# A change to a kernel

A Trainium2 kernel in raw Bass. Each change is traced through the code before it is run; then its result is given, and at the end why.

## The inputs

From the reference program:

~~~python
D_MODEL = 1024
BATCH = 1
SEQ = 512
DEPTH = 1
DEC_BATCH = 8
DEC_SEQ = 1
PAST_LEN = 4096
PAGE_SIZE = 128
CHUNK = 128
A_HEADS = 8
A_HEAD_DIM = D_MODEL // A_HEADS
A_WIDTH = A_HEADS * A_HEAD_DIM
B_HEAD_DIM = 64
B_HEADS = D_MODEL // B_HEAD_DIM
B_WIDTH = B_HEADS * B_HEAD_DIM
W_LORA = 64
A_LORA = 64
G_LORA = 128
SHIFT_WIDTH = 3 * B_WIDTH + W_LORA + A_LORA + G_LORA
OFF_U = 0
OFF_V = A_WIDTH
OFF_SHIFT = 2 * A_WIDTH
OFF_GATE_A = OFF_SHIFT + SHIFT_WIDTH
OFF_GATE_B = OFF_GATE_A + D_MODEL
IN_COLS = OFF_GATE_B + D_MODEL
N_GROUPS = 4
EXPERTS_PER_GROUP = 8
N_EXPERTS = N_GROUPS * EXPERTS_PER_GROUP
TOP_K = 2
D_EXPERT = 256
RMS_EPS = 1e-6
LN_EPS = 1e-5
GN_EPS = 64e-5
kernel_name = 'hybrid_sgu_rwkv7_hmoe_step'
~~~

The reference program's inputs, by name, type and shape:

~~~text
x_prompt: float32 [1, 512, 1024]
x_sample: float32 [8, 1, 1024]
state_wkv: float32 [1, 8, 16, 64, 64]
state_shift: float32 [1, 8, 3328]
norm_mix_w: float32 [1, 1024]
w_in: float32 [1, 1024, 7424]
sgu_ln_w: float32 [1, 8, 128]
sgu_ln_b: float32 [1, 8, 128]
sgu_w_s: float32 [1, 8, 128, 128]
sgu_b: float32 [1, 8, 128]
rwkv_mu: float32 [1, 3328]
w_lora_up: float32 [1, 64, 1024]
w_bias: float32 [1, 1024]
a_lora_up: float32 [1, 64, 1024]
a_bias: float32 [1, 1024]
g_lora_up: float32 [1, 128, 1024]
k_k: float32 [1, 1024]
k_a: float32 [1, 1024]
r_k: float32 [1, 16, 64]
lnx_w: float32 [1, 16, 64]
lnx_b: float32 [1, 16, 64]
proj_a: float32 [1, 1024, 1024]
proj_b: float32 [1, 1024, 1024]
w_out: float32 [1, 1024, 1024]
norm_ffn_w: float32 [1, 1024]
router_group: float32 [1, 1024, 4]
router_group_bias: float32 [1, 4]
router_expert: float32 [1, 1024, 32]
router_expert_bias: float32 [1, 32]
moe_w_gate: float32 [1, 32, 1024, 256]
moe_w_up: float32 [1, 32, 1024, 256]
moe_w_down: float32 [1, 32, 256, 1024]
norm_final_w: float32 [1024]
~~~

## The kernel

This version passes the check below. Parts that the changes do not touch are left out, as marked.

~~~python
import math
from collections import namedtuple
from contextlib import ExitStack
import concourse.bass as bass
from concourse import mybir
F32 = mybir.dt.float32
I32 = mybir.dt.int32
ALU = mybir.AluOpType
ACT = mybir.ActivationFunctionType
AX = mybir.AxisListType
P = 128
D = 1024
NK = D // P
TP = 512
TS = 8
T = TP + TS
TH = T // 2
NT = TP // P
HD = 64
NP = D // P
CH = 64
# ... lines 22 to 28 stand in the diff
NSH = SHIFT // P
OFF_GA = OFF_SHIFT + SHIFT
OFF_GB = OFF_GA + D
NE = 32
NG = 4
# ... lines 34 to 44 left out
VEC = {name: (n * NP, NSH if name == "rwkv_mu" else NP) for n, name in enumerate(VEC_NAMES)}
# ... lines 46 to 54 left out
    def __init__(self, eng, sem, base=0):
        self.eng, self.sem, self.n, self.base = eng, sem, 0, base
    def did(self, ins):
        ins.then_inc(self.sem, 1)
        self.n += 1
    def wait(self):
        self.eng.wait_ge(self.sem, self.base + self.n)
# ... lines 62 to 70 left out
        step.did(eng.scalar_tensor_tensor(out=t, in0=t, scalar=-0.5, in1=x, op0=ALU.mult, op1=ALU.mult))
        step.wait()
        step.did(eng.scalar_tensor_tensor(out=y, in0=t, scalar=1.5, in1=y, op0=ALU.add, op1=ALU.mult))
# ... lines 74 to 79 left out
    start, rows = VEC[name]
# ... lines 81 to 83 left out
    def sem(name):
        sems.append(nc.alloc_semaphore(name))
        return sems[-1]
# ... lines 87 to 92 left out
def constants(eng, m, step, s_ident, wide):
    def select(view, op, base, pattern, cm, fill):
        step.wait()
        step.did(eng.affine_select(out=view, in_=view, compare_op=op, fill=fill, base=base,
                                   pattern=pattern, channel_multiplier=cm))
    step.did(eng.memset(m.ident[:, :], 0.0))
    step.did(eng.memset(wide[:, :, :], 0.0))
# ... lines 100 to 103 left out
    select(m.ident[:, :], ALU.not_equal, 0, [[-1, P]], 1, 1.0)
# ... lines 105 to 110 left out
    for half in range(2):
        rows = m.causal[HD * half:HD * (half + 1), :]
        select(rows[:, 0:CH], ALU.is_gt, 0, [[1, CH]], -1, 0.0)
        select(rows[:, CH:P], ALU.is_ge, 0, [[1, CH]], -1, 0.0)
    for n, b in enumerate((1,) + LEVELS):
        above = n == 0
        part = wide[:, n, :].rearrange("p (a two b) -> p a two b", two=2, b=b)[:, :, 1 if above else 0, :]
        step.wait()
        step.did(eng.memset(part, 1.0))
        select(part, ALU.is_ge, 0 if above else -b, [[-2 * b, P // (2 * b)], [0, b]], 1, 0.0)
        select(part, ALU.is_ge, b - 1 if above else 2 * b - 1, [[2 * b, P // (2 * b)], [0, b]], -1, 0.0)
        select(wide[:, n, :], ALU.not_equal, 0, [[-1, P]], 1, 1.0)
# ... lines 123 to 130 stand in the diff
    step.did(eng.tensor_tensor(diff[:, TP:T], prev, cols[:, TP + 1:T + 1], ALU.subtract))
    step.wait()
    step.did(eng.scalar_tensor_tensor(out=out, in0=diff[:, :], scalar=mu, in1=cols[:, 1:T + 1],
                                      op0=ALU.mult, op1=ALU.add))
    step.wait()
def first_rows(eng, m, pair, own, sem):
    other = slice(HD, P) if own.start == 0 else slice(0, HD)
    which = own.start // HD
    first = m.cum[own, pair, 0:CH]
    then = m.cum[own, pair, 1:CH + 1]
    eng.tensor_tensor(m.bk[own, pair, own], m.br[own, pair, 0:CH], m.pi[own, pair, :], ALU.mult).then_inc(sem, 1)
    eng.tensor_tensor(m.bk[own, pair, other], m.k[own, pair, 0:CH], m.pi[own, pair, :], ALU.mult).then_inc(sem, 1)
    eng.tensor_tensor(m.L[own, pair, which, 0:CH], m.kk[own, pair, 0:CH], first, ALU.mult).then_inc(sem, 1)
    eng.tensor_tensor(m.L[own, pair, which, CH:P], m.r[own, pair, 0:CH], then, ALU.mult).then_inc(sem, 1)
# ... lines 145 to 156 left out
def head_blocks(m, h):
    v, u = m.w_uv[:, h % 2, 0], m.w_uv[:, h % 2, 1]
    low, high = slice(0, NK // 2), slice(NK // 2, NK)
# ... lines 160 to 169 left out
def state_update(eng, m, step, j):
    part = slice(8 * j, 8 * j + 8)
    over_i = lambda x: x.unsqueeze(1).to_broadcast([P, 8, HD])
    over_j = lambda x: x.unsqueeze(2).to_broadcast([P, 8, HD])
# ... lines 174 to 187 left out
def product(eng, bank, w, x, first=True, last=True):
# ... lines 189 to 194 left out
def rkv_blocks(m, w, s):
    low, high = w[:, s % SETS, 0:NK // 2, :], w[:, s % SETS, NK // 2:NK, :]
    half = NK // 2 * P
    as_block = lambda flat, at: flat[:, at:at + half].rearrange("p (k c) -> p k c", c=P)
    tail = (NP - 2) * T
    if s == RKV_SETS - 1:
        dead = w[:, (s - 2) % SETS, :, :].rearrange("p k c -> p (k c)")
        sums = [as_block(dead, n * half) for n in range(3)]
    elif s % 2 == 0:
        sums = [as_block(m.v_flat, tail), as_block(m.v_flat, tail + half), as_block(m.wide[2], tail)]
    else:
        sums = [as_block(m.kk_flat, tail), as_block(m.kk_flat, tail + half), as_block(m.wide[1], tail + half)]
    b12 = low[:, :, P:2 * P]
    return Blocks(low[:, :, 0:P], b12, high[:, :, 0:P], high[:, :, P:2 * P], b12, *sums)
def phase_inputs(nc, m, a):
    ctx, sb, ps, sem = open_phase(nc)
    with ctx:
        w = sb("rk_w", [P, SETS, NK, 2 * P])
        lw = m.sv[:, :, :].rearrange("p n c -> p (n c)")[:, 0:2 * P].rearrange("p (e c) -> p e c", e=2)
        cols = [[sb(f"rk_cols{n}{e}", [P, T + 1]) for e in range(2)] for n in range(2)]
        before = [sb(f"rk_before{e}", [P, T]) for e in range(2)]
# ... lines 216 to 224 left out
        half = sb("x_half", [P, NT + 1])
        x_tile = [m.wide[1][0:P, j * D:(j + 1) * D] for j in range(NT)] + [m.wide[2][0:TS, 0:D]]
        sq = m.wide[2][:, D:2 * D]
        rows = m.k_flat[:, 0:P]
        shift_rows = m.k_flat[0:SHIFT_ROWS, P:3 * P].rearrange("r (n c) -> r n c", n=2)
        wide = m.k_flat[:, 3 * P:(4 + len(LEVELS)) * P].rearrange("p (n c) -> p n c", c=P)
# ... lines 231 to 245 left out
        lo, hi = slice(0, HD), slice(HD, P)
        early, late = slice(1, 1 + TH), slice(1 + TH, 1 + T)
# ... lines 248 to 250 left out
        s_x = [sem(f"t_x{j}") for j in range(NT + 1)]
        s_vec, s_sq, s_ms, s_rstd, s_scaled, s_xt, s_xe, s_zero, s_table, s_vt, s_ve, s_shift, s_ident, s_const = \
            (sem("t_" + n) for n in ("vec", "sq", "ms", "rstd", "scaled", "xt", "xe", "zero", "table", "vt", "ve", "shift",
                                     "ident", "const"))
# ... lines 255 to 270 left out
        def _(eng):
            constants(eng, m, Steps(eng, s_const), s_ident, wide)
# ... lines 273 to 309 left out
        def _(eng):
            for j in range(NT):
                eng.dma_start(x_tile[j], a["x_prompt"][0, j * P:(j + 1) * P, :]).then_inc(s_x[j], 16)
            eng.dma_start(x_tile[NT], a["x_sample"][:, 0, :]).then_inc(s_x[NT], 16)
            for name in VEC_NAMES[NVEC_ACT:]:
                load_vec(eng, name)
            for n in range(2):
                at = OFF_SHIFT + 3 * D + n * P
                eng.dma_start(lora_w[:, n], w_cols(a["w_in"], slice(at, at + P))).then_inc(s_lora_w[n], 16)
            eng.dma_start(ws[:, :, :], a["sgu_w_s"][0].rearrange("h t s -> t h s")).then_inc(s_ws, 16)
            def load(s):
                first = OFF_SHIFT + RKV[s % 3] * D + s // 3 * 2 * P
                eng.dma_start(w[:, s % SETS], w_cols(a["w_in"], slice(first, first + 2 * P))).then_inc(s_w[s % SETS], 16)
# ... lines 323 to 340 left out
        def _(eng):
# ... lines 342 to 357 left out
            eng.transpose(psv[:, 0:NVEC], rows[0:NVEC, :], m.ident[0:NVEC, 0:NVEC]).then_inc(s_vt, 1)
# ... lines 359 to 447 left out
        def _(eng):
            eng.wait_ge(s_zero, 1)
            eng.activation(half[:, :], ms[:, :], ACT.Square).then_inc(s_table, 1)
# ... lines 451 to 454 left out
            for j in range(NT + 1):
                n = P if j < NT else TS
                eng.wait_ge(s_x[j], 16)
# ... lines 458 to 463 left out
            for j in range(2, NT):
                eng.activation(x_tile[j], x_tile[j], ACT.Copy, scale=rstd[:, j:j + 1]).then_inc(s_scaled_late, 1)
            def turned(s):
# ... lines 467 to 469 left out
                eng.activation(cols[s % 2][0][:, late], bank_x[:, 0:TH], ACT.Copy).then_inc(s_t1, 1)
            for n in range(2):
                eng.wait_ge(s_lp, n + 1)
                eng.activation(split(xcols[:, n, 1:T + 1]), halves(psl[n]), ACT.Copy).then_inc(s_le, 1)
# ... lines 474 to 476 left out
                if n == 0:
                    eng.activation(m.lora_in[0:HD, :], xs[0:HD, 0, :], ACT.Tanh).then_inc(s_lora, 1)
                    eng.activation(m.lora_in[HD:P, :], xs[HD:P, 0, :], ACT.Copy).then_inc(s_lora, 1)
# ... lines 480 to 492 left out
            def kept_sums(p):
                eng.wait_ge(s_bo, p + 1)
                eng.activation(split(ta[p % 2][:, :]), halves(psz), ACT.Copy).then_inc(s_bo_read, 1)
# ... lines 496 to 521 left out
            def shifted(s, e):
# ... lines 523 to 531 left out
                eng.activation(before[e][:, 1:TP], src[:, 1:TP], ACT.Copy, scale=mu).then_inc(s_before, 1)
            def first_block(s):
                eng.wait_ge(s_prod, 7 * s + 3)
                eng.activation(cols[s % 2][0][:, early], bank_x[:, 0:TH], ACT.Copy).then_inc(s_xf, 1)
# ... lines 536 to 571 left out
        def _(eng):
            def root(first, last):
                at = slice(first, last)
# ... lines 575 to 577 left out
                rsqrt(eng, Steps(eng, s_rstd, RSQRT_STEPS if first else 0), rstd[:, at], ms[:, at], half[:, at])
            def columns(at, j):
                n = P if j < NT else TS
                for h in range(2):
                    eng.wait_ge(s_xt, 2 * at + h + 1)
                    w = vec(m, "norm_mix_w")[:, 4 * h:4 * h + 4].unsqueeze(2).to_broadcast([P, 4, n])
# ... lines 584 to 616 left out
            step.did(eng.tensor_tensor(prev[:, :, :], m.shift_prev[:, 0:3 * NP, :],
                                       vec(m, "rwkv_mu")[:, 0:3 * NP].unsqueeze(2).to_broadcast([P, 3 * NP, TS]), ALU.mult))
# ... lines 619 to 639 left out
            def u2(s):
                a, b = cols[s % 2]
# ... lines 642 to 646 left out
            def u3(s):
                a, b = cols[s % 2]
                eng.wait_ge(s_prod, 7 * s + 4)
                eng.tensor_tensor(b[:, late], bank_y[:, 0:TH], a[:, late], ALU.add).then_inc(s_sum, 1)
            def c22(s):
                b = cols[s % 2][1]
# ... lines 653 to 655 left out
            def c21(s):
                a = cols[s % 2][0]
                eng.wait_ge(s_prod, 7 * s + 6)
                eng.tensor_tensor(a[:, late], bank_y[:, 0:TH], a[:, late], ALU.add).then_inc(s_sum, 1)
            def c12(s):
                b = cols[s % 2][1]
# ... lines 662 to 664 left out
            def mixed(s, e, out):
                c = at_row(s % 3, s // 3 * 2 + e)
                eng.wait_ge(s_before, 2 * s + e + 1)
                eng.scalar_tensor_tensor(out=out, in0=cols[s % 2][e][:, 1:T + 1], scalar=keep[:, c:c + 1], in1=before[e][:, :],
# ... lines 669 to 686 left out
            def products(p):
                eng.wait_ge(s_mixed, 2 * (p // 2 * 3 + 1) + p % 2 + 1)
                step.wait()
                for own, other in ((lo, hi), (hi, lo)):
                    last = eng.scalar_tensor_tensor(out=m.v[other, p, :], in0=m.r[own, p, :], scalar=vec(m, "r_k")[own, p:p + 1],
                                                    in1=m.k[own, p, :], op0=ALU.mult, op1=ALU.mult)
# ... lines 693 to 764 left out
def load_uv(eng, m, a, slot, h):
    for n, off in enumerate((OFF_V, 0)):
        eng.dma_start(m.w_uv[:, slot, n], w_cols(a["w_in"], slice(h * P + off, h * P + off + P))).then_inc(m.s_uv[slot], 16)
def phase_chunks(nc, m, a):
    ctx, sb, ps, sem = open_phase(nc)
    with ctx:
        pi, L, bk = m.pi, m.L, m.bk
        bkt = sb("ck_bkt", [P, NP, P])
        wv = sb("ck_wv", [P, NP, 2, HD])
# ... lines 774 to 780 stand in the diff
        sh = m.lora_in[0:3 * NSH, 0:3 * P].rearrange("r (n c) -> r n c", n=3)
        sto = m.kk_flat[0:HD, 0:NP * P].rearrange("i (n c) -> i n c", c=P)
        bank = [[m.psv[:, 0], m.psv[:, 1], ps("ck_b02", [P, 512]), ps("ck_b03", [P, 512])],
                [ps(f"ck_b1{n}", [P, 512]) for n in range(4)]]
        s_step, s_zero, s_px, s_pi, s_ar, s_bk, s_fin, s_sto, s_out = \
            (sem("k_" + n) for n in ("step", "zero", "px", "pi", "ar", "bk", "fin", "sto", "out"))
        s_lw, s_sv, s_sh, s_sv_e, s_sh_e, s_t2 = (sem("k_" + n) for n in ("lw", "sv", "sh", "sv_e", "sh_e", "t2"))
# ... lines 788 to 799 stand in the diff
        def b4(ap):
# ... lines 801 to 807 stand in the diff
                    yield n, g * GP + n, own, other
        def tokens(c):
            return slice(c * CH, (c + 1) * CH)
        def running(c, first, last):
            return m.cum[:, :, c * (CH + 1) + first:c * (CH + 1) + last]
# ... lines 813 to 824 left out
        def _(eng):
            def scores(c, g):
                b = bank[g]
                if c:
# ... lines 829 to 831 left out
                    eng.wait_ge(s_w_e[g], c * NL)
                for n in range(GP):
                    p = g * GP + n
                    for rows, which in ((lo, 0), (hi, 1)):
                        eng.matmul(b4(b[0])[rows, n, :], bk[rows, p, rows], L[rows, p, which, :], start=True, stop=True)
                    for rows, others, which in ((lo, hi, 0), (hi, lo, 1)):
                        last = eng.matmul(b4(b[1])[others, n, :], bk[rows, p, others], L[rows, p, which, :],
                                          start=True, stop=True)
                last.then_inc(s_eo[g], 1)
            def turn_x(c, g):
# ... lines 842 to 848 stand in the diff
                if c:
                    eng.wait_ge(s_st[g], c)
                elif g == 1:
                    eng.wait_ge(s_sh_e, 1)
                for n in range(GP):
                    p = g * GP + n
                    last = eng.transpose(b4(b[2])[:, n, :], bk[:, p, :], m.ident[:, :])
                last.then_inc(s_tk[g], 1)
            def turn_v(c, g):
# ... lines 858 to 860 left out
                elif g == 1:
                    eng.wait_ge(s_sv_e, 1)
                for n, p, own, other in heads(g):
                    last = eng.matmul(b64(b[3])[other, n, :], m.v[own, p, tokens(c)], m.ident[own, own], start=True, stop=True)
                last.then_inc(s_tb[g], 1)
            def level(c, lv):
                for g in range(G):
                    if lv == 0:
                        eng.wait_ge(s_z1[g], c + 1)
                        eng.wait_ge(s_lk[g], 2 * c + 2)
# ... lines 871 to 878 stand in the diff
                        old_rhs(c, g)
                    if lv == 3:
                        old_y(c, g)
# ... lines 882 to 901 stand in the diff
                    last = eng.matmul(b64(bank[g][0])[lo, n, :], L[:, p, 1, 0:CH], wv[:, p, 1, :], start=True, stop=True)
                last.then_inc(s_rhs[g], 1)
            def old_y(c, g):
                eng.wait_ge(s_rh_e[g], c * 2 + 1)
                for n in range(GP):
                    p = g * GP + n
                    eng.matmul(b64(bank[g][0], GP * HD)[lo, n, :], wv[:, p, 0, :], L[:, p, 0, CH:P], start=True, stop=True)
                    last = eng.matmul(b64(bank[g][0], GP * HD)[hi, n, :], wv[:, p, 1, :], L[:, p, 1, CH:P], start=True, stop=True)
                last.then_inc(s_ry[g], 1)
            def corrected(c, g):
                eng.wait_ge(s_rh_e[g], c * 2 + 2)
                eng.wait_ge(s_x_e[g], c * NL + NL)
                for n, p, own, other in heads(g):
                    last = eng.matmul(b64(bank[g][2])[own, n, :], X[other, p, :], rh[other, p, :], start=True, stop=True)
                last.then_inc(s_u[g], 1)
            def new_state(c, g):
                eng.wait_ge(s_u_e[g], c * 2 + 2)
                for n in range(GP):
                    p = g * GP + n
                    eng.matmul(b64(bank[g][2])[lo, n, :], bkt[:, p, 0:HD], wv[:, p, 0, :], start=True, stop=True)
                    last = eng.matmul(b64(bank[g][2])[hi, n, :], bkt[:, p, HD:P], wv[:, p, 1, :], start=True, stop=True)
                last.then_inc(s_s[g], 1)
            def new_y(c, g):
                mb = mbs[c % 2]
                for n in range(GP):
                    p = g * GP + n
                    eng.matmul(b64(bank[g][3])[lo, n, :], wv[lo, p, 0, :], mb[lo, p, CH:P], start=True, stop=True)
                    last = eng.matmul(b64(bank[g][3])[hi, n, :], wv[hi, p, 1, :], mb[hi, p, CH:P], start=True, stop=True)
                last.then_inc(s_y[g], 1)
            for n in range(3):
                last = eng.transpose(bank[1][2][0:3 * NSH, n * P:(n + 1) * P],
                                     m.shift_last[:, 3 * n:3 * n + 3, :].rearrange("p t c -> p (t c)"), m.ident[:, :])
# ... lines 934 to 937 left out
            for n in range(6):
                for rows in (lo, hi):
                    last = eng.matmul(bank[1][3][rows, n * HD:(n + 1) * HD],
                                      V[rows, n, :], m.ident[rows, rows], start=True, stop=True)
            last.then_inc(s_sv, 1)
            for c in range(NC):
                for g in range(G):
                    turn_x(c, g)
                for g in range(G):
                    turn_bk(c, g)
                for g in range(G):
                    turn_v(c, g)
                for lv in range(NL):
                    level(c, lv)
                if c + 1 < NC:
                    scores(c + 1, 0)
                for g in range(G):
# ... lines 955 to 957 left out
                for g in range(G):
                    new_state(c, g)
                for g in range(G):
                    new_y(c, g)
            for g in range(G):
                eng.wait_ge(s_st[g], NC)
                for n in range(GP):
                    last = eng.transpose(b4(bank[g][2])[0:HD, n, :], st[:, g * GP + n, :], m.ident[:, :])
# ... lines 966 to 972 left out
        def _(eng):
# ... lines 974 to 979 left out
            eng.activation(V[:, 1, :].rearrange("p (b n) -> p b n", b=TS), m.lw_sample[:, :, :].rearrange("p n b -> p b n"),
                           ACT.Exp).then_inc(s_lw, 1)
            for n, t in ((0, m.r), (2, m.k), (3, m.v), (4, m.kk), (5, m.br)):
                eng.activation(V[:, n, :].rearrange("p (b n) -> p b n", b=TS), t[:, :, TP:T].rearrange("p n b -> p b n"),
                               ACT.Copy).then_inc(s_lw, 1)
            eng.wait_ge(s_sh, 1)
            eng.activation(sh[:, :, :], bank[1][2][0:3 * NSH, 0:3 * P].rearrange("r (n c) -> r n c", n=3), ACT.Copy)\
               .then_inc(s_sh_e, 1)
            eng.wait_ge(s_sv, 1)
            eng.activation(m.sv[:, :, :], bank[1][3][:, 0:6 * HD].rearrange("p (n j) -> p n j", n=6), ACT.Copy)\
               .then_inc(s_sv_e, 1)
# ... lines 991 to 997 stand in the diff
                        eng.wait_ge(s_y[g], c)
                        eng.activation(wv[lo, grp(g), 0, :], st[lo, grp(g), :], ACT.Copy).then_inc(s_s0[g], 1)
                for g in range(G):
                    eng.wait_ge(s_tk[g], c + 1)
                    eng.activation(bkt[:, grp(g), :], b4(bank[g][2]), ACT.Copy).then_inc(s_bkt[g], 1)
                eng.wait_ge(s_tb[1], c + 1)
                eng.activation(wv[hi, grp(1), 0, :], b64(bank[1][3])[hi], ACT.Copy).then_inc(s_v_e[1], 1)
                eng.activation(wv[lo, grp(1), 1, :], b64(bank[1][3])[lo], ACT.Copy).then_inc(s_v_e[1], 1)
                for lv in range(NL):
# ... lines 1007 to 1020 stand in the diff
                        for g in range(G):
                            eng.wait_ge(s_ry[g], c + 1)
                            eng.activation(m.r[:, grp(g), tokens(c)], b64(bank[g][0], GP * HD), ACT.Copy).then_inc(s_rh_e[g], 1)
                for g in range(G):
                    eng.wait_ge(s_u[g], c + 1)
                    eng.activation(wv[lo, grp(g), 0, :], b64(bank[g][2])[lo], ACT.Copy).then_inc(s_u_e[g], 1)
            for g in range(G):
                eng.wait_ge(s_fin, g + 1)
                eng.activation(sto[:, grp(g), :], b4(bank[g][2])[0:HD], ACT.Copy).then_inc(s_sto, 1)
        @block.vector
        def _(eng):
            step = Steps(eng, s_step)
            def masked_n(c, g):
                eng.wait_ge(s_eo[g], c + 1)
                eng.tensor_tensor(mbs[c % 2][:, grp(g), :], b4(bank[g][0]),
                                  m.causal[:, :].unsqueeze(1).to_broadcast([P, GP, P]), ALU.mult).then_inc(s_mb[g], 1)
            def masked_k(c, g, rows, which):
                mask = m.causal[:, :].unsqueeze(1).to_broadcast([P, GP, P])
                eng.wait_ge(s_eo[g], c + 1)
                eng.tensor_tensor(L[rows, grp(g), which, :], b4(bank[g][1])[rows], mask[rows], ALU.mult).then_inc(s_lk[g], 1)
            def corrected(c, g):
                eng.wait_ge(s_u[g], c + 1)
                eng.tensor_copy(wv[hi, grp(g), 1, :], b64(bank[g][2])[hi]).then_inc(s_u_e[g], 1)
            def new_state(c, g):
# ... lines 1045 to 1047 left out
                step.did(eng.tensor_tensor(st[:, grp(g), :], b64(bank[g][2]), st[:, grp(g), :], ALU.add))
                step.wait()
                eng.tensor_tensor(st[:, grp(g), :], st[:, grp(g), :],
                                  running(c, CH, CH + 1)[:, grp(g), :].to_broadcast([P, GP, HD]), ALU.mult).then_inc(s_st[g], 1)
                y = m.r[:, grp(g), tokens(c)]
                eng.wait_ge(s_y[g], c + 1)
                eng.wait_ge(s_rh_e[g], c * 2 + 2)
                eng.tensor_tensor(y, b64(bank[g][3]), y, ALU.add).then_inc(s_y_e[g], 1)
            for g in range(G):
                masked_n(0, g)
            for g in range(G):
                masked_k(0, g, hi, 0)
                masked_k(0, g, lo, 1)
            eng.wait_ge(s_zero, 2)
            for c in range(NC):
                eng.wait_ge(s_tb[0], c + 1)
                eng.tensor_copy(wv[hi, grp(0), 0, :], b64(bank[0][3])[hi]).then_inc(s_v_e[0], 1)
# ... lines 1065 to 1076 stand in the diff
                        eng.wait_ge(s_rhs[1], c + 1)
                        a_rows(eng, c + 1, lo, 0)
                    if lv == 3 and c + 1 < NC:
                        eng.wait_ge(s_ry[0], c + 1)
                        eng.wait_ge(s_ry[1], c + 1)
# ... lines 1082 to 1085 left out
                for g in range(G):
# ... lines 1087 to 1090 left out
                for g in range(G):
# ... lines 1092 to 1096 left out
        def _(eng):
            def with_diagonal(c, g):
                eng.wait_ge(s_mb[g], c + 1)
                eng.tensor_tensor(nb[:, grp(g), :], mbs[c % 2][:, grp(g), 0:CH],
                                  m.ident2[:, :].unsqueeze(1).to_broadcast([P, GP, CH]), ALU.add).then_inc(s_nb[g], 1)
                eng.wait_ge(s_nb[g], c + 1)
# ... lines 1103 to 1109 stand in the diff
            for g in range(G):
                eng.sem_inc(s_s0[g], 2)
            for g in range(G):
                with_diagonal(0, g)
            for c in range(NC - 1):
                eng.wait_ge(s_pi, c + 1)
                eng.wait_ge(s_tb[0], c + 1)
                eng.wait_ge(s_tb[1], c + 1)
# ... lines 1118 to 1126 left out
                for g in range(G):
                    with_diagonal(c + 1, g)
                eng.wait_ge(s_x1[1], c + 2)
                for g in range(G):
                    eng.wait_ge(s_st[g], c + 1)
                    eng.wait_ge(s_y[g], c + 1)
                    eng.tensor_copy(wv[hi, grp(g), 1, :], st[hi, grp(g), :]).then_inc(s_s0[g], 1)
            for g in range(G):
# ... lines 1135 to 1142 left out
        def _(eng):
# ... lines 1144 to 1151 left out
            eng.wait_ge(s_sto, G)
# ... lines 1153 to 1155 left out
def phase_gating(nc, m, a):
    ctx, sb, ps, sem = open_phase(nc)
    with ctx:
# ... lines 1159 to 1180 left out
        kept = ps("uv_kept", [P, 512])
# ... lines 1182 to 1186 left out
        aa_kept, wr_kept = kept[:, 0:HD], kept[:, HD:2 * HD]
        part = lambda j: slice(8 * j, 8 * j + 8)
        over_i = lambda x: x.unsqueeze(1).to_broadcast([P, 8, HD])
        early, late = slice(0, TH), slice(TH, T)
# ... lines 1191 to 1219 left out
        def _(eng):
            def turn_v(h):
# ... lines 1222 to 1225 left out
                for c in range(NT):
                    eng.transpose(pst[:, c * P:(c + 1) * P], gv[:, h % 2, c * P:(c + 1) * P], m.ident[:, :])
                eng.transpose(psx[0:TS, 0:P], gv[:, h % 2, TP:T], m.ident[:, :]).then_inc(s_t, 1)
            def spatial(h):
# ... lines 1230 to 1234 left out
                eng.transpose(psw[:, 0:TS], vns[0:TS, h * P:(h + 1) * P], m.ident[0:TS, 0:TS]).then_inc(s_sp, 1)
# ... lines 1236 to 1290 left out
        def _(eng):
# ... lines 1292 to 1297 left out
            for h in range(NP + 1):
# ... lines 1299 to 1302 left out
                eng.activation(tile_a(h)[:, late], bank_x[:, 0:TH], ACT.Copy).then_inc(s_t1, 1)
# ... lines 1304 to 1312 left out
        def _(eng):
# ... lines 1314 to 1317 left out
            def state_begin():
# ... lines 1319 to 1322 left out
                do(eng.tensor_reduce(dot[:, :], dots[:, :, :], AX.X, ALU.add))
# ... lines 1324 to 1327 left out
            def state_sums(j):
                step.wait()
                step.did(eng.tensor_reduce(m.sa[:, part(j)], T1[:, 0], AX.X, ALU.add))
# ... lines 1331 to 1427 left out
def load_set(eng, m, a, i):
# ... lines 1429 to 1432 left out
    eng.dma_start(m.w_set[:, i % SETS], w_cols(src, slice(first, first + 2 * P))).then_inc(m.s_set[i % SETS], 16)
def phase_merge(nc, m, a):
    ctx, sb, ps, sem = open_phase(nc)
    with ctx:
# ... lines 1437 to 1468 left out
        def rows_of(i):
            kind, q = GATES_AHEAD[i]
            return gate_rows if kind == "gate" else a_rows if q < NP // 2 else b_rows
# ... lines 1472 to 1479 left out
        def _(eng):
            eng.dma_start(m.gf[:, :], a["norm_ffn_w"].partition_broadcast(P).rearrange("p l d -> p (l d)")).then_inc(m.s_rt, 16)
            for name, cols in (("group", slice(0, NG)), ("expert", slice(NG, NG + NE))):
                eng.dma_start(m.rt[:, :, cols], a["router_" + name][0].rearrange("(k p) c -> p k c", p=P)).then_inc(m.s_rt, 16)
# ... lines 1484 to 1589 left out
        def _(eng):
# ... lines 1591 to 1601 left out
            for i in range(1, n_sets):
# ... lines 1603 to 1610 left out
                eng.activation(dst[:, 0, late], bank_x[:, 0:TH], ACT.Copy).then_inc(s_t1, 1)
# ... lines 1612 to 1618 left out
                if p < NP:
# ... lines 1620 to 1622 left out
                    eng.activation(split(og[:, p % 3, :]), halves(psl), ACT.Copy).then_inc(s_og, 1)
                    eng.wait_ge(s_og, p + 1)
                    eng.activation(ogs[:, p, :], og[:, p % 3, TP:T], ACT.Copy).then_inc(s_ogs, 1)
# ... lines 1626 to 1814 left out
def load_gate_up(eng, m, a, x, expert, halved=False):
    for half, sem in enumerate(m.s_gate_up[x][:1 + halved]):
        rows = slice(half * NK // 2, (half + 1) * NK // 2) if halved else slice(0, NK)
# ... lines 1818 to 1827 left out
def phase_tail(nc, m, a):
    ctx, sb, ps, sem = open_phase(nc)
    NTT = NT + 1
    NL = NG + NE
    with ctx:
# ... lines 1833 to 1840 left out
        half = sb("tl_half", [P, NTT])
# ... lines 1842 to 1919 left out
        s_x = [sem(f"o_in{j}") for j in range(NTT)]
# ... lines 1921 to 1939 left out
        at = {j: i for i, j in enumerate(order)}
# ... lines 1941 to 1951 left out
        def _(eng):
            for j in range(NT):
                eng.dma_start(x2w[:, j, :], a["x_prompt"][0, j * P:(j + 1) * P, :]).then_inc(s_x[j], 16)
            eng.dma_start(x2s[0:TS, :], a["x_sample"][:, 0, :]).then_inc(s_x[NT], 16)
# ... lines 1956 to 2012 left out
        def _(eng):
# ... lines 2014 to 2025 left out
            for t in (oh, rk, top, logits, member, pg):
                eng.memset(t[tuple([slice(None)] * len(t.shape))], 0.0).then_inc(s_io, 1)
# ... lines 2028 to 2069 left out
        def _(eng):
# ... lines 2071 to 2212 left out
            def turn_h(out):
                eng.transpose(psh[:, 0:P], sg[:, out, :], m.ident[:, :]).then_inc(s_ht, 1)
# ... lines 2215 to 2281 left out
            def kept(ps2, j):
# ... lines 2283 to 2304 left out
        def _(eng):
# ... lines 2306 to 2316 left out
            def evacuate(j, half, s_from, s_to):
# ... lines 2318 to 2320 left out
                eng.activation(xnT[:, j % 2, 4 * half:4 * half + 4, :], psT[:, half, :].rearrange("p (k t) -> p k t", t=P),
                               ACT.Copy).then_inc(s_to, 1)
# ... lines 2323 to 2342 left out
            def rows(at):
                eng.activation(xgT[:, at, 0:4, :], psT[:, 0, :].rearrange("p (k s) -> p k s", s=P), ACT.Copy).then_inc(s_xgT, 1)
# ... lines 2345 to 2347 left out
            eng.activation(yo[:, 0, :], psA[:, 0, :], ACT.Copy).then_inc(s_first, 1)
            eng.wait_ge(s_first_t, 1)
            to = xgT[:, 0, :, 0:CAP].rearrange("p (h q) s -> p q h s", h=2)
            for b in range(2):
                eng.activation(to[:, 2 * b:2 * b + 2], psT[:, b, 0:2 * P].rearrange("p (q h s) -> p q h s", q=2, h=2),
                               ACT.Copy).then_inc(s_xgT, 1)
# ... lines 2354 to 2360 left out
            def hidden(out):
                eng.activation(hT[:, out, :, :], psh[:, 0:P].rearrange("p (k s) -> p k s", s=CAP), ACT.Copy).then_inc(s_hte, 1)
# ... lines 2363 to 2402 left out
            def scale_final(i, nth):
                eng.wait_ge(s_gain, nth)
                eng.wait_ge(s_root, i + 1)
                eng.activation(gained[final[i]], gained[final[i]], ACT.Copy, scale=rstd[0:size[final[i]], i:i + 1]).then_inc(s_rows, 1)
# ... lines 2407 to 2416 left out
        def _(eng):
# ... lines 2418 to 2424 left out
            def add(j):
                eng.wait_ge(s_x[j], 16)
# ... lines 2427 to 2439 left out
            def stats(first, last):
                cols = slice(first, last)
# ... lines 2442 to 2449 left out
            def choose(group):
# ... lines 2451 to 2460 left out
                w32, b4, b32, most = trial[:, 0:count, :], q4[:, 0:count, :], marks[:, 0:count, :], mx[:, 0:count]
# ... lines 2462 to 2554 left out
            eng.tensor_tensor(gx[:, :, :], logits[:, :, 0:NG], pg[:, :].unsqueeze(2).to_broadcast([P, NTT, NG]), ALU.subtract)\
               .then_inc(s_d, 1)
            eng.tensor_tensor(top[:, 1, :], top[:, 1, :], top[:, 0, :], ALU.subtract).then_inc(s_e, 1)
            for h, rows in enumerate(halves_of):
# ... lines 2559 to 2576 left out
            def weights():
                eng.wait_ge(s_exp, 2)
                do(eng.tensor_reduce(pg[:, :], gx[:, :, :], AX.X, ALU.add))
# ... lines 2580 to 2582 left out
            def extras():
# ... lines 2584 to 2589 left out
                do(eng.tensor_tensor(past, end[:, :].unsqueeze(1).to_broadcast([P, EXTRA, NE]),
                                     nth[:, :].unsqueeze(2).to_broadcast([P, EXTRA, NE]), ALU.is_le))
                do(eng.tensor_reduce(owner[:, :], past, AX.X, ALU.add))
# ... lines 2593 to 2595 left out
            def overflow_lists():
# ... lines 2597 to 2600 left out
                do(eng.tensor_tensor(work, oh[:, :, :, :], late[:, :].unsqueeze(1).unsqueeze(1).to_broadcast([P, 2, NTT, NE]), ALU.mult))
                do(eng.tensor_reduce(lates[:, :, :], work, AX.X, ALU.add))
# ... lines 2603 to 2608 left out
                do(eng.tensor_tensor(flags, nth[:, :].unsqueeze(1).unsqueeze(1).to_broadcast(lists16),
                                     lates[:, :, :].unsqueeze(3).to_broadcast(lists16), ALU.is_equal))
                do(eng.tensor_tensor(at_list_x[:, :, :, 0:EXTRA], flags, val[:, :, :].unsqueeze(3).to_broadcast(lists16), ALU.mult))
                for c in range(2):
                    do(eng.tensor_tensor(flags[:, c], flags[:, c], rstd[:, :].unsqueeze(2).to_broadcast([P, NTT, EXTRA]), ALU.mult))
                slots64 = [P, 2, NTT, CAP]
                do(eng.tensor_tensor(at_slot_x, slots.unsqueeze(1).unsqueeze(1).to_broadcast(slots64),
                                     spot[:, :, :].unsqueeze(3).to_broadcast(slots64), ALU.is_equal))
                eng.sem_inc(s_over, 1)
            def extra_indices():
# ... lines 2619 to 2621 left out
                for h, rows in enumerate(halves_of):
# ... lines 2623 to 2629 left out
            def diagonals():
                eng.wait_ge(s_gu, NE - 4)
                for d, j in enumerate((0, 1, 2)):
                    for c in range(2):
                        step.did(eng.tensor_scalar(diag[:, d, c, :], m.ident[:, :], m.weight[:, c, at[j]:at[j] + 1], None, ALU.mult))
# ... lines 2635 to 2690 left out
            def root(i):
                y, x, t = rstd[:, i:i + 1], fms[:, i:i + 1], half[:, i:i + 1]
# ... lines 2693 to 2723 left out
def build(nc, a):
# ... lines 2725 to 2733 left out
    whole, sb = scope()
    with whole:
# ... lines 2736 to 2746 left out
        m.s_gate_up = [[whole.enter_context(nc.semaphore(f"s_gate_up{x}{half}")) for half in range(2)] for x in range(SLOTS)]
        m.s_down = [whole.enter_context(nc.semaphore(f"s_down{x}")) for x in range(DOWNS)]
        m.ident, m.below, m.ones = (sb(n, [P, P]) for n in ("ident", "below", "ones"))
# ... lines 2750 to 2753 left out
        wide = m.wide = [sb(n, [P, NK * T]) for n in ("xT", "bonus_all", "r_all")]
        m.xT, m.bonus, m.r = (t.rearrange("p (k t) -> p k t", t=T) for t in wide)
        m.wgu = [t[:, 0:NK * 2 * DE].rearrange("p (n k f) -> p n k f", n=2, f=DE) for t in wide]
        spare = sb("spare", [P, NP * NC * (CH + 1)])
        m.w_hi = spare[:, 0:NK // 2 * D]
        mixer, sb = scope()
# ... lines 2760 to 2766 stand in the diff
            m.lw_sample = sb("lw_sample", [P, NP, TS])
            m.lora_in = sb("lora_in", [P, T])
            m.gate_in = sb("gate_in", [P, T])
            m.sv = sb("sv", [P, 6, HD])
# ... lines 2771 to 2810 left out
        late, sb = scope()
        with late:
            m.wd = [sb(f"wd{x}", [P, DE // P, D]) for x in range(3)]
            both = sb("w_expert3", [P, 6 * D])
            m.wgu.append(both[:, 0:4 * D].rearrange("p (n k f) -> p n k f", n=2, f=DE))
            m.wd.append(both[:, 4 * D:6 * D].rearrange("p (k c) -> p k c", c=D))
# ... lines 2817 to 2834 left out
~~~

## The check

Each version is built for the chip and then run in the instruction-level simulator with its race detector on. The run must end, and the outputs must be finite and agree with the reference within bounds. A version can fail by a data race, a semaphore race, a deadlock, NaN or inf, wrong values, a read of memory that it has not written, or a refusal by the build. The simulator fills memory that was never written with NaN and refuses most reads of bytes that still belong to an earlier tile. The race detector takes semaphore waits and drains, with what follows from them, as order. Queue order serves between TensorE's matmuls and transposes, except in the row-tile case below; on another engine it does not order a compute instruction's write after an earlier compute instruction's read, whatever the distance. It also counts as data races, when nothing orders them, two engines on one PSUM bank and 32-partition quadrant, reads included; two matmuls from different row tiles of one tiling mode into one bank and quadrant; and two Pool instructions in which different Q7 cores both read or both write the same 16 partitions, the cores being counted from each operand's start partition. A wait on an engine's compute instruction covers its earlier compute instructions. Most reads of SBUF or PSUM bytes last written under another tensor's name are refused, padding included.

## Change 1, to the kernel above

~~~diff
--- before.py
+++ after.py
@@ -22,7 +22,8 @@
 NC = TP // CH
 G = 2
 GP = NP // G
-LEVELS = (2, 4, 8, 16, 32)
+LEVELS = (2, 4, 8, 16)
+BL = 32
 OFF_V = D
 OFF_SHIFT = 2 * D
 SHIFT = 3 * D + 256
@@ -123,8 +124,12 @@
     step.wait()
     for half in range(2):
         own = slice(HD * half, HD * (half + 1))
-        step.did(eng.tensor_copy(m.levels[own, :, :], wide[own, :, own]))
+        step.did(eng.tensor_copy(m.singles[own, :], wide[own, 0, own]))
         step.did(eng.tensor_copy(m.ident2[own, :], m.ident[own, own]))
+    step.wait()
+    for quarter in range(4):
+        own = slice(BL * quarter, BL * (quarter + 1))
+        step.did(eng.tensor_copy(m.levels[own, :, :], wide[own, 1:, own]))
     step.wait()
 def shift_mix(eng, step, m, cols, diff, out, mu, prev):
     step.did(eng.tensor_tensor(diff[:, 0:TP], cols[:, 0:TP], cols[:, 1:TP + 1], ALU.subtract))
@@ -774,7 +779,7 @@
         mbs = [sb(f"ck_mb{n}", [P, NP, P]) for n in range(2)]
         nb = sb("ck_nb", [P, NP, CH])
         X = sb("ck_X", [P, NP, CH])
-        Z = sb("ck_Z", [P, NP, CH])
+        Z = sb("ck_Z", [P, NP, BL])
         V = sb("ck_V", [P, NP, CH])
         rh = sb("ck_rh", [P, NP, HD])
         st = sb("ck_st", [P, NP, HD])
@@ -788,12 +793,13 @@
         first_v, first_u = m.w_uv[:, 0, 0], m.w_uv[:, 0, 1]
         def pair_sems(name):
             return [sem(f"k_{name}{g}") for g in range(G)]
+        s_none = sem("k_none")
         s_eo, s_tk, s_tb, s_zt, s_w, s_x, s_z, s_rhs, s_ry, s_u, s_y, s_s = \
             (pair_sems(n) for n in ("eo", "tk", "tb", "zt", "w", "x", "z", "rhs", "ry", "u", "y", "s"))
         s_mb, s_lk, s_nb, s_bkt, s_v_e, s_x1, s_z1, s_w_e, s_x_e, s_z_e, s_rh_e, s_u_e, s_y_e, s_st, s_s0 = \
             (pair_sems(n) for n in ("mb", "lk", "nb", "bkt", "v_e", "x1", "z1", "w_e", "x_e", "z_e", "rh_e", "u_e",
                                     "y_e", "st", "s0"))
-        NL = len(LEVELS)
+        NL = len(LEVELS) + 1
         block = ctx.enter_context(nc.Block())
         def grp(g):
             return slice(g * GP, (g + 1) * GP)
@@ -801,7 +807,14 @@
             return ap[:, 0:GP * P].rearrange("p (n c) -> p n c", c=P)
         def b64(ap, at=0):
             return ap[:, at:at + GP * HD].rearrange("p (n c) -> p n c", c=HD)
+        def b32(ap):
+            return ap[:, 0:GP * BL].rearrange("p (n c) -> p n c", c=BL)
+        def bx(g):
+            return b64(bank[g][3], GP * HD)
+        def rows_of(half, j):
+            return slice(half.start + BL * j, half.start + BL * (j + 1))
         lo, hi = slice(0, HD), slice(HD, P)
+        cols_of = [slice(BL * j, BL * (j + 1)) for j in range(2)]
         def heads(g):
             for n in range(GP):
                 for own, other in ((lo, hi), (hi, lo)):
@@ -842,7 +855,9 @@
                 eng.wait_ge(s_x1[g], c + 1)
                 eng.wait_ge(s_mb[g], c + 1)
                 for n, p, own, other in heads(g):
-                    last = eng.matmul(b64(bank[g][0])[own, n, :], X[own, p, :], m.ident[own, own], start=True, stop=True)
+                    for j, cols in enumerate(cols_of):
+                        rows = rows_of(own, j)
+                        last = eng.matmul(b32(bank[g][0])[rows, n, :], X[rows, p, cols], m.ident[rows, rows], start=True, stop=True)
                 last.then_inc(s_zt[g], 1)
             def turn_bk(c, g):
                 b = bank[g]
@@ -871,8 +886,13 @@
                     else:
                         eng.wait_ge(s_z_e[g], c * (NL - 1) + lv)
                     for n, p, own, other in heads(g):
-                        last = eng.matmul(b64(bank[g][1])[other if lv else own, n, :], nb[own, p, :], Z[own, p, :],
-                                          start=True, stop=True)
+                        if lv < NL - 1:
+                            for j, cols in enumerate(cols_of):
+                                last = eng.matmul(b32(bank[g][1])[rows_of(other if lv else own, j), n, :], nb[rows_of(own, j), p, cols],
+                                                  Z[rows_of(own, j), p, :], start=True, stop=True)
+                        else:
+                            last = eng.matmul(b32(bank[g][1])[rows_of(other, 1), n, :], nb[rows_of(own, 0), p, cols_of[1]],
+                                              Z[rows_of(own, 0), p, :], start=True, stop=True)
                     last.then_inc(s_w[g], 1)
                 for g in range(G):
                     if lv == 2:
@@ -882,20 +902,30 @@
                 for g in range(G):
                     if lv == 0:
                         eng.wait_ge(s_bkt[g], c + 1)
-                        eng.wait_ge(s_v_e[g], c * 2 + 2)
+                        eng.wait_ge(s_none, G)
                     else:
                         eng.wait_ge(s_x_e[g], c * NL + lv)
                     eng.wait_ge(s_w_e[g], c * NL + lv + 1)
-                    for n, p, own, other in heads(g):
-                        at = other if lv else own
-                        if lv < NL - 1:
-                            new_z = eng.matmul(b64(bank[g][2])[own, n, :], X[at, p, :], V[at, p, :], start=True, stop=True)
-                        new_x = eng.matmul(b64(bank[g][3])[other, n, :], V[at, p, :], X[at, p, :], start=True, stop=True)
                     if lv < NL - 1:
-                        new_z.then_inc(s_z[g], 1)
-                    new_x.then_inc(s_x[g], 1)
+                        update(g, other_half=lv > 0, both=lv < NL - 2)
+                    else:
+                        for n, p, own, other in heads(g):
+                            last = eng.matmul(bx(g)[rows_of(other, 0), n, cols_of[1]], V[rows_of(other, 1), p, 0:BL],
+                                              X[rows_of(other, 1), p, cols_of[1]], start=True, stop=True)
+                        last.then_inc(s_x[g], 1)
+            def update(g, other_half, both):
+                for n, p, own, other in heads(g):
+                    for j, cols in enumerate(cols_of):
+                        at = rows_of(other if other_half else own, j)
+                        if both or j == 0:
+                            new_z = eng.matmul(b32(bank[g][2])[rows_of(own, j), n, :], X[at, p, cols], V[at, p, 0:BL],
+                                               start=True, stop=True)
+                        new_x = eng.matmul(bx(g)[rows_of(other, j), n, cols], V[at, p, 0:BL], X[at, p, cols], start=True, stop=True)
+                new_z.then_inc(s_z[g], 1)
+                new_x.then_inc(s_x[g], 1)
             def old_rhs(c, g):
                 eng.wait_ge(s_s0[g], c * 2 + 2)
+                eng.wait_ge(s_v_e[g], c * 2 + 2)
                 for n in range(GP):
                     p = g * GP + n
                     eng.matmul(b64(bank[g][0])[hi, n, :], L[:, p, 0, 0:CH], wv[:, p, 0, :], start=True, stop=True)
@@ -991,7 +1021,7 @@
             for c in range(NC):
                 for g in range(G):
                     eng.wait_ge(s_zt[g], c + 1)
-                    eng.activation(Z[:, grp(g), :], b64(bank[g][0]), ACT.Copy).then_inc(s_z1[g], 1)
+                    eng.activation(Z[:, grp(g), :], b32(bank[g][0]), ACT.Copy).then_inc(s_z1[g], 1)
                 for g in range(G):
                     if c:
                         eng.wait_ge(s_st[g], c)
@@ -1007,14 +1037,15 @@
                     if lv < NL - 1:
                         for g in range(G):
                             eng.wait_ge(s_z[g], c * (NL - 1) + lv + 1)
-                            eng.activation(Z[:, grp(g), :], b64(bank[g][2]), ACT.Copy).then_inc(s_z_e[g], 1)
+                            eng.activation(Z[:, grp(g), :], b32(bank[g][2]), ACT.Copy).then_inc(s_z_e[g], 1)
                     if lv == 2:
                         for g in range(G):
                             eng.wait_ge(s_rhs[g], c + 1)
                             eng.activation(rh[:, grp(g), :], b64(bank[g][0]), ACT.Copy).then_inc(s_rh_e[g], 1)
                     for g in range(G):
                         eng.wait_ge(s_x[g], c * NL + lv + 1)
-                        eng.activation(X[:, grp(g), :], b64(bank[g][3]), ACT.Copy).then_inc(s_x_e[g], 1)
+                        kept = slice(0, CH) if lv < NL - 1 else cols_of[1]
+                        eng.activation(X[:, grp(g), kept], bx(g)[:, :, kept], ACT.Copy).then_inc(s_x_e[g], 1)
                     if lv == 0 and c + 1 < NC:
                         exponentials(c + 1)
                     if lv == 3:
@@ -1065,12 +1096,17 @@
                 eng.tensor_copy(wv[lo, grp(0), 1, :], b64(bank[0][3])[lo]).then_inc(s_v_e[0], 1)
                 for lv in range(NL):
                     if lv == 0 and c == 0:
-                        eng.wait_ge(s_sv, 1)
+                        eng.wait_ge(s_sv_e, 1)
+                        for g in range(G):
+                            eng.memset(bx(g), 0.0).then_inc(s_none, 1)
                     for g in range(G):
                         eng.wait_ge(s_w[g], c * NL + lv + 1)
-                        eng.tensor_tensor(V[:, grp(g), :], b64(bank[g][1]),
-                                          m.levels[:, lv + 1, :].unsqueeze(1).to_broadcast([P, GP, CH]), ALU.mult)\
-                           .then_inc(s_w_e[g], 1)
+                        if lv < NL - 1:
+                            eng.tensor_tensor(V[:, grp(g), 0:BL], b32(bank[g][1]),
+                                              m.levels[:, lv, :].unsqueeze(1).to_broadcast([P, GP, BL]), ALU.mult)\
+                               .then_inc(s_w_e[g], 1)
+                        else:
+                            eng.tensor_copy(V[:, grp(g), 0:BL], b32(bank[g][1])).then_inc(s_w_e[g], 1)
                     if lv == 2 and c + 1 < NC:
                         eng.wait_ge(s_px, c + 1)
                         eng.wait_ge(s_rhs[0], c + 1)
@@ -1103,7 +1139,7 @@
                 if c:
                     eng.wait_ge(s_u[g], c)
                 eng.tensor_tensor(X[:, grp(g), :], nb[:, grp(g), :],
-                                  m.levels[:, 0, :].unsqueeze(1).to_broadcast([P, GP, CH]), ALU.mult).then_inc(s_x1[g], 1)
+                                  m.singles[:, :].unsqueeze(1).to_broadcast([P, GP, CH]), ALU.mult).then_inc(s_x1[g], 1)
             eng.memset(st[:, :, :], 0.0).then_inc(s_zero, 1)
             eng.memset(wv[:, :, :, :], 0.0).then_inc(s_zero, 1)
             eng.wait_ge(s_zero, 2)
@@ -2760,7 +2796,8 @@
         with mixer:
             m.headones, m.causal = (sb(n, [P, P]) for n in ("headones", "causal"))
             m.ident2 = sb("ident2", [P, CH])
-            m.levels = sb("levels", [P, 1 + len(LEVELS), CH])
+            m.singles = sb("singles", [P, CH])
+            m.levels = sb("levels", [P, len(LEVELS), BL])
             m.shift_prev = sb("shift_prev", [P, NSH, TS])
             m.shift_last = sb("shift_last", [P, TS + 1, NSH])
             m.half_bias = sb("half_bias", [P, 3, NP])
~~~

### Trace

1. Diff hunks in order.
- `LEVELS` drops 32 and `BL = 32` appears.
- `constants` copies `wide[own, 0, own]` to `m.singles`, then four 32-row pieces of `wide[own, 1:, own]` to `m.levels`.
- `Z` shrinks to `[P, NP, BL]`.
- `s_none` is new, and `NL = len(LEVELS) + 1` = 5.
- `b32`, `bx` (columns 256 to 511 of `bank[g][3]`), `rows_of` and `cols_of` are new.
- `turn_x` makes 32x32 transposes into `b32(bank[g][0])`.
- `level`'s W product uses 32x32 blocks in bank 1, with a special last level.
- The level 0 update loses `eng.wait_ge(s_v_e[g], c * 2 + 2)` and gains `eng.wait_ge(s_none, G)`. `update` writes bank 2 and `bx(g)`.
- `old_rhs` gains the `s_v_e` wait.
- ScalarE reads `b32` for Z and `bx` for X.
- VectorE waits on `s_sv_e` instead of `s_sv`, memsets both `bx(g)`, and masks `V[..., 0:BL]` or copies it at the last level.
- Pool uses `m.singles`, and the allocations follow.

2. Constants. `wide` has 1 + 4 = 5 planes: n=0 is the pair mask and n=1..4 are b=2,4,8,16. `wide[own, 1:, own]` is [32, 4, 32], which equals `m.levels[own]` at `[P, 4, 32]`. Starts 0, 32, 64 and 96 keep source and destination on the same partitions. A `step.wait()` precedes the copies. Is level indexing right? `m.levels[:, lv, :]` for lv=0..3 gives b=2,4,8,16, the old `lv + 1` planes. That agrees.

3. Algebra. Levels 0..3 act on diagonal 32x32 blocks. At lv=4, W is `nb[own0, cols1]`^T times `Z[own0]` into rows (other,1). `new_x` is V^T times X22 into (other,0), columns 32..63. The old product gave X_new[0,1] = V[1,0]^T X[1,1], with the same sign. V at (other,1) is read with `V[rows_of(other, 1), p, 0:BL]`, the rows just written.
At lv=3, `both=lv < NL - 2` is False, so only j=0 of Z is renewed. ScalarE still copies all of `b32(bank[g][2])`, whose j=1 rows hold lv=2 data: written, unused later. The last-level copy of `b32(bank[g][1])` likewise reads (other,0) rows left by lv=3.

4. Is the lower off-diagonal block of X zero for `corrected`? Rows (other,1), columns 0..31 of `bx` come only from the memset, since `update` writes only `cols` of its own j. A matmul with `start=True` clears bits, not data. In a later chunk the upper block in `bx` is stale until lv=4 rewrites it; the diagonal products never read it. Values hold up.

5. Row tiles. At lv=1 to 3, W goes from (own,j) to (other,j), Z from (other,j) to (own,j) in bank 2, and X from (other,j) to (other,j) in bank 3. Within each batch every quadrant of a bank gets one row tile. At lv=4 the quadrant (other,0) of bank 3 gets row tile (other,1), after `s_x_e[g] >= c*NL+lv` has covered the lv=3 matmuls. No overlap there. All outputs are fp32, and the 32-row starts are legal for TensorE.

6. Counts. `s_z` has one increment for each of lv 0..3 per chunk, matching `c * (NL - 1) + lv + 1`. `s_x`, `s_w` and `s_w_e` have five per chunk, matching `c * NL`. `s_none` reaches 2 = G in chunk 0 and is not cleared between chunks. Can the memset deadlock? VectorE waits on `s_sv_e`, which ScalarE raises after `s_sv`; TensorE raises that before chunk 0. No cycle follows from the printed lines.

7. The memsets, chunk 0. VectorE has passed `wait_ge(s_tb[0], 1)` and now `wait_ge(s_sv_e, 1)`. `memset(bx(0))` in bank[0][3] comes after turn_v(0,0). Its own earlier reads of that bank are on the same engine and in other columns. For `memset(bx(1))`, who else is in bank[1][3]? TensorE's `turn_v(0, 1)` waits `s_sv_e >= 1` and writes `b64(b[3])[other, n, :]`, columns 0..255, all four quadrants, raising `s_tb[1]`. VectorE never waits on `s_tb[1]` before the memset: the preceding waits are `s_eo`, `s_zero`, `s_tb[0]` and `s_sv_e`. `s_zero` is raised by two Pool memsets, whose printed neighbours carry no wait on `s_tb[1]`. Both engines are released by the same `s_sv_e` and nothing separates them. The columns are disjoint, but the Trainium skill's PSUM page says that two engines on one bank and quadrant collide whatever the address. This is an unordered pair.

8. ScalarE in the same place. It waits `s_tb[1] >= 1` and reads `b64(bank[1][3])[hi]` and `[lo]` into `wv`. The VectorE memset of `bx(1)` is not ordered with these reads either: VectorE takes only `s_sv_e`, raised earlier on ScalarE's stream, and ScalarE does not wait on `s_none`.

9. The moved `s_v_e` wait. At lv=0 TensorE's `update(1, ...)` waits on `s_bkt[1] >= c+1`, `s_none >= 2` and `s_w_e[1] >= 5c+1`. Does one of these cover ScalarE's two reads of bank[1][3]? `s_bkt[1]` is raised before them in ScalarE's stream. `s_w_e[1]` is VectorE's, behind `s_w[1]`, which is behind `s_z1[1]` and `s_lk[1]`: `s_z1` is an earlier ScalarE instruction. None covers the reads. `update(1)` then writes `bx(1)`, in the same bank and all four quadrants. The old wait `s_v_e[1] >= 2c+2` closed this pair; now it comes in `old_rhs` at lv=2, after the lv=0 and lv=1 work. For c=0 the required value 2 is not tested until then; for c=3 it is 8, and for c=7 it is 16, with the same gap in each.
The lv=1 update is behind `s_x_e[1] >= 5c+1`, raised later on ScalarE, so it is ordered. Only lv=0 is open.

10. Group 0 of the same move: VectorE copies bank[0][3] to `wv` before its `w_e[0]` multiply, and the wait on `s_w_e[0]` covers its earlier instructions. That pair is closed.
Is the data of `wv` safe? `old_rhs` now waits for `s_v_e` directly before reading `wv`, so no stale operand reaches it.

11. Remaining places. `Z` and `V` only shrink in use. V's first VectorE write used to wait on `s_sv`, and `s_sv_e` follows it, so the TensorE reads of V are still over. `m.singles` is written in `constants` in an earlier phase. The space change is a reduction. The semaphore total cannot be formed from the printed lines; only one is added.

12. Weighing. Values, counts and operand rules close. Two unordered PSUM pairs remain on bank[1][3]: the VectorE memset of `bx(1)` against `turn_v(0, 1)` and ScalarE's v reads, and TensorE's lv=0 `new_x` against ScalarE's v reads in every chunk. The first is met in chunk 0, and both are missing orderings rather than lucky timings. The forecast is a data race by PSUM bank conflict.

Verdict before the run: it fails with a data race (chance of passing: 5 in 100).

### Result

The version failed with a data race.

~~~text
PsumBankConflict: PSUM bank conflict (core 0): DVE WRITE(ck_b13) and the earlier PE WRITE(ck_b13) both use PSUM bank 7, partitions 0-31, and nothing orders them: the earlier instruction is PE instruction #619 and engine DVE is only synchronized with PE instructions through #611.
Prior Instruction I-2189 :  PE Matmult out=[dt.float32@ck_b13_set+192:[[512, 64], [1, 64]]] in=[dt.float32@ident_set+8256:[[128, 64], [1, 64]], dt.float32@v_all_set+269880:[[4160, 64], [1, 64]]] start_tensor_calc=True stop_tensor_calc=True tile_size=(64, 64) tile_position=(64, 0)  update:S[k_tb1]++1
Current Instruction I-7723 : DVE Memset out=[dt.float32@ck_b13_set+256:[[512, 128], [1, 256]]] mode=Const constant=0  update:S[k_none]++1
~~~

## Trying a fix

Step 7 found it: the message's DVE memset is `bx(1)` in `ck_b13`, raising `k_none`; PE #619 is in `turn_v(0, 1)`, raising `k_tb1`. Steps 8 and 9 add ScalarE's reads. `s_v_e[1]` at 2 covers both before the memset; `update(1)` needs it every chunk.

~~~diff
--- before.py
+++ after.py
@@ -903,4 +903,5 @@
                     if lv == 0:
                         eng.wait_ge(s_bkt[g], c + 1)
+                        eng.wait_ge(s_v_e[g], c * 2 + 2)
                         eng.wait_ge(s_none, G)
                     else:
@@ -1097,5 +1098,5 @@
                 for lv in range(NL):
                     if lv == 0 and c == 0:
-                        eng.wait_ge(s_sv_e, 1)
+                        eng.wait_ge(s_v_e[1], 2)
                         for g in range(G):
                             eng.memset(bx(g), 0.0).then_inc(s_none, 1)
~~~

`s_v_e[1]` reaches 2 after ScalarE's reads, behind `s_tb[1]` and `s_sv_e`, so the memsets follow every earlier access. The restored wait orders the level 0 `update` after the v reads in each chunk. ScalarE needs nothing from VectorE's level 0 to raise `s_v_e[1]`, so no cycle appears in the printed lines. No semaphore or space is added. What remains is a hidden fault, in the unseen lines or in how the zeroed block of `bx` is kept. Chance of passing: 84 in 100.

The patched version passed the check.

The run confirms that the two hunks together pass; neither ran alone, and nothing ran on a chip. The patch cures the fault. The cause's "`update(1)` needs it every chunk" is too wide once the memset is ordered: in chunk 0 `s_none` already carries it. Step 10 shows that group 0 never needed it. The postponed `s_v_e` wait is given up, and the one in `old_rhs` is now redundant.

## Why change 1 failed

The deciding rule is that two engines may not touch one PSUM bank and quadrant unordered, whatever the columns. The check's text and the Trainium skill's PSUM page both give it. Before the change no memset wrote `bank[1][3]`, and TensorE's level 0 products waited for the v reads. The page reports a hardware error, wrong reads and dropped writes when accesses overlap, so results on a chip could be wrong (not run).

The trace in hindsight. The forecast of failure was right, by the cause in the message, and step 7 decided it. Step 9's numbers recount: NC is 8, and 2c + 2 gives 2, 8 and 16 for chunks 0, 3 and 7. The failing run settles step 7 only. Steps 8 and 9, the pairs with ScalarE's reads, appear in no run's message; the patched version has a wait for each. The first three lines of `turn_v` and the chunk-boundary lines on VectorE are left out, so steps 7 and 9 rest on the printed waits, which the message bears out for step 7.

To carry over. When a change puts a new buffer into free columns of a PSUM bank in use, or moves a wait, list every engine's access to that bank and quadrant since the last common wait, and check an ordering for each pair, for each group separately.
